# A change to a kernel

A Trainium2 kernel in raw Bass. Each change is traced through the code before it is run; then its result is given, and at the end why.

## The inputs

From the reference program:

~~~python
D_MODEL = 1024
BATCH = 1
SEQ = 256
DEPTH = 1
ATT_HEADS = 16
ATT_KV_HEADS = 2
ATT_HEAD_DIM = 64
WINDOW = 128
ROPE_DIM = ATT_HEAD_DIM // 4
ROPE_THETA = 500000.0
ML_HEADS = 8
ML_QK_DIM = 64
ML_V_DIM = 128
ML_CHUNK = 64
GATE_CAP = 15.0
PEER_HEADS = 8
PEER_KEY_DIM = 128
N_KEYS = 128
N_EXPERTS = N_KEYS * N_KEYS
PEER_TOPK = 16
PEER_TOKEN_BLOCK = 128
EPS = 1e-6
ATT_Q_W = ATT_HEADS * ATT_HEAD_DIM
ATT_KV_W = ATT_KV_HEADS * ATT_HEAD_DIM
ML_QK_W = ML_HEADS * ML_QK_DIM
ML_V_W = ML_HEADS * ML_V_DIM
IN_SPLITS = (ATT_Q_W, ATT_KV_W, ATT_KV_W, ML_QK_W, ML_QK_W, ML_V_W, ML_HEADS, ML_HEADS, ML_V_W, D_MODEL, D_MODEL)
IN_WIDTH = ATT_Q_W + 2 * ATT_KV_W + 2 * ML_QK_W + 2 * ML_V_W + 2 * ML_HEADS + 2 * D_MODEL
SB_HEADS = 8
SB_HEAD_DIM = 64
SB_WIDTH = SB_HEADS * SB_HEAD_DIM
Q_BLOCK = 128
HG_HEADS = 4
HG_KEY_DIM = 128
HG_VAL_DIM = 128
HG_KEY_WIDTH = HG_HEADS * HG_KEY_DIM
HG_WIDTH = HG_HEADS * HG_VAL_DIM
HG_CHUNK = 64
MIX_WIDTH = SB_WIDTH + HG_WIDTH
def setup_inputs(seed=0):
    out = dict(first_inputs(seed))
    for name, value in second_inputs(seed + 1).items():
        if name != "x":
            out[name + "_2"] = value
    return out
def setup_inputs(seed=0):
    import zlib
    import numpy as np
    out = dict(_drawn_inputs(seed))
    spreads = {}
    factors = {'ml_i_bias': 8.0,
     'q_norm_gain': 6.15,
     'k_norm_gain': 6.124,
     'attn_sinks': 28.399,
     'ml_out_norm_gain': 3.222,
     'norm1_g_2': 4.511,
     'q_norm_g_2': 25.824,
     'k_norm_g_2': 27.954,
     'lb_table_2': 3.214,
     'hg_norm_g_2': 8.0,
     'norm2_g_2': 13.508}
    for name, (base, spread) in spreads.items():
        noise = np.random.default_rng([zlib.crc32(name.encode()), seed]).standard_normal(out[name].shape)
        drawn = base * np.exp(spread * noise) if base else spread * noise
        out[name] = __import__('jax').numpy.asarray(drawn.astype(out[name].dtype))
    for name, factor in factors.items():
        out[name] = (out[name] * factor).astype(out[name].dtype)
    return out
~~~

## The kernel

This version passes the check below. Parts that the changes do not touch are left out, as marked.

~~~python
from contextlib import ExitStack
import numpy as np
import concourse.bass as bass
from concourse import mybir
F32 = mybir.dt.float32
R32 = mybir.dt.float32r
U32 = mybir.dt.uint32
I32 = mybir.dt.int32
ALU = mybir.AluOpType
ACT = mybir.ActivationFunctionType
AX = mybir.AxisListType.X
P = 128
S = 256
NB = S // P
D = 1024
KT = D // P
EPS = 1e-6
NEG = -1e30
AH, AKV, AD = 16, 2, 64
ROPE = AD // 4
RH = ROPE // 2
ROPE_THETA = 500000.0
MH, MQ, MV = 8, 64, 128
CAP = 15.0
# ... lines 25 to 28 left out
AK0 = AQ0 + AH * AD
AV0 = AK0 + AKV * AD
MQ0 = AV0 + AKV * AD
MK0 = MQ0 + MH * MQ
MV0 = MK0 + MH * MQ
MI0 = MV0 + MH * MV
MF0 = MI0 + MH
MO0 = MF0 + MH
# ... lines 37 to 39 left out
SH, SD = 8, 64
HH, HK, HV = 4, 128, 128
# ... lines 42 to 48 stand in the diff
W2N = 3 * SBW + 2 * HH * HK + 2 * HGW + 2 * D
CW = 512
LB = 3
# ... lines 52 to 54 left out
LOG_EXP = "natural_log_exp_and_others"
HALF = CW // 2
SLOTS = 2
# ... lines 58 to 67 left out
def build(nc, a, out):
    ctx = ExitStack()
    with ctx:
        def sb(name, shape, dt=F32):
            return ctx.enter_context(nc.sbuf_tensor(name, shape, dt))
        made = {}
        def sem(name):
# ... lines 75 to 81 stand in the diff
        w_hi = sb("w_hi", [P, 2, KT, HALF], R32)
        w_lo = sb("w_lo", [P, 2, KT, HALF], R32)
# ... lines 84 to 86 left out
        hT_lo = sb("hT_lo", [P, KT, S], R32)
        hT_hi = sb("hT_hi", [P, KT, S], R32)
# ... lines 89 to 91 left out
        ps = ctx.enter_context(nc.psum_tensor("ps", [P, 8, 512], F32))
        class Area:
            def __init__(self, at=0):
                self.at = at
            def take(self, *shape, dt=F32):
                n = int(np.prod(shape))
                v = (arena_r if dt == R32 else arena)[:, self.at:self.at + n]
                self.at += n
                assert self.at <= 23808, self.at
                if dt not in (F32, R32):
                    v = v.bitcast(dt)
                if len(shape) > 1:
                    names = "abcdef"[:len(shape)]
                    v = v.rearrange(f"p ({' '.join(names)}) -> p {' '.join(names)}",
                                    **{k: s for k, s in zip(names[1:], shape[1:])})
                return v
        ident = sb("ident", [P, P])
# ... lines 109 to 111 left out
        with ExitStack() as shared:
            restart64 = shared.enter_context(nc.sbuf_tensor("restart64", [P, HH * S], F32))
# ... lines 114 to 120 stand in the diff
        freq = sb("freq", [P, RH])
# ... lines 122 to 126 left out
        p1 = one.take(NB, AH * AD + 2 * AKV * AD + 2 * MH)
        at_gates = one.at
        sga = one.take(KT, S)
        sgm = one.take(KT, S)
        mo = one.take(NB, MH * MV)
# ... lines 132 to 136 left out
        at_q = one.at
        qT = one.take(KT, S)
        kT = one.take(AKV, S)
        at_att = one.at
# ... lines 141 to 143 left out
        wl = one.take(MH, 3, P)
        at_kd = one.at
        kd = one.take(NB, 2 * AKV * AD)
# ... lines 147 to 154 stand in the diff
        hmT_hi = Area(at_mq).take(KT, S, dt=R32)
        hmT_lo = Area(at_mva).take(KT, S, dt=R32)
        mixT_hi = Area(at_att).take(KT, S, dt=R32)
        mixT_lo = Area(at_att + KT * S).take(KT, S, dt=R32)
        def probs_of(k):
            b, _, n = ATT_GROUPS[k]
# ... lines 161 to 163 left out
        two = Area()
# ... lines 165 to 232 left out
        eps_col = sb("eps_col", [P, 1])
        sbgain = sb("sbgain", [P, 2])
        hgain = sb("hgain", [P, 1])
        lbt = sb("lbt", [P, 2, HH])
        lbs = sb("lbs", [P, 5, HH])
        hst2 = sb("hst2", [P, 3, NB, 2 * SH])
# ... lines 239 to 245 stand in the diff
        aT = sb("aT", [P, NB, MH])
        em = sb("em", [P, NB, MH])
        rows = sb("rows", [MH, 6, S])
        den = sb("den", [P, 4, NB, MH])
# ... lines 250 to 260 left out
        w1 = wview(a["w_in"])
        chunks = []
        halves = []
        def add_split(name, *views):
            for g in range(len(views)):
                halves.append((len(chunks), g))
# ... lines 267 to 273 stand in the diff
        NW1 = len(chunks)
        for nm in ("w_branch_attn", "w_branch_mlstm", "w_out"):
            for c in range(2):
                add_columns(nm, wview(a[nm]), c * CW)
        NML = NW1 + 2
# ... lines 279 to 286 left out
        for nm, c in w2_order:
# ... lines 288 to 290 left out
        for nm, t in (("branch_sb", 0), ("branch_hg", KU)):
# ... lines 292 to 306 left out
        unit = {half: 2 * u for u, half in enumerate(halves)}
# ... lines 308 to 310 left out
        FLAT = ("down", "branch_sb", "branch_hg")
# ... lines 312 to 315 left out
        for n, (nm, views) in enumerate(chunks):
            for g in range(len(views)):
                per_slot[n % SLOTS, g] = per_slot.get((n % SLOTS, g), 0) + 16
                loads[n, g] = per_slot[n % SLOTS, g]
# ... lines 320 to 363 stand in the diff
        REST0 = 14
# ... lines 365 to 377 left out
        def _(sp):
            for b in range(NB):
                sp.dma_start(xres[:, b, :], a["x"][b * P:(b + 1) * P, :]).then_inc(sem(f"x_loaded{b}"), 16)
            for n, (nm, views) in enumerate(chunks):
# ... lines 382 to 392 left out
                for g, v in enumerate(views):
                    m = n - SLOTS
                    if m >= 0:
                        for half in ((g,) if len(chunks[m][1]) == 2 else (0,)):
                            sp.wait_ge(sem("lo_ready"), unit[m, half] + 2)
                    if nm == "down":
                        to = raw_half(n, g).rearrange("p (r t) c -> p r (t c)", r=2)
                    elif nm in FLAT:
                        to = raw_half(n, g).rearrange("p t c -> p (t c)").rearrange("p (t c) -> p t c", c=CW)
                    else:
                        to = raw_half(n, g)[:, :, 0:v.shape[2]]
                    if n in (0, NPEER) and g == 0:
# ... lines 405 to 410 stand in the diff
                    sp.wait_ge(sem("x5_ready"), 2 * b + e + 1)
                    sp.dma_start(out[b * P:(b + 1) * P, es], xres[:, b, es]).then_inc(sem("stored"), 16)
            sp.wait_ge(sem("stored"), NB * 2 * 16)
        @block.gpsimd
        def _(pool):
            step = [0]
            def link(ins):
                step[0] += 1
                ins.then_inc(sem("pool_step"), 1)
                pool.wait_ge(sem("pool_step"), step[0])
# ... lines 421 to 477 left out
            for g in range(NB * PH):
                if g % PR == 0:
                    pool.wait_ge(sem("routed"), g // PR + 1)
                for k in range(TOPK):
                    if g:
                        pool.wait_ge(sem("row_free"), (g - 1) * TOPK + k + 1)
                    elif k == ARENA_ROWS:
                        pool.wait_ge(sem("unit_used"), unit[NPEER - 1, 1] + 2)
# ... lines 486 to 489 left out
                lower_parts(pool, n, g)
# ... lines 491 to 521 stand in the diff
            for b in range(NB):
# ... lines 523 to 537 stand in the diff
                ins.then_inc(sem("qk_turned"), 1)
            def attend(k):
# ... lines 540 to 549 left out
                    ins.then_inc(sem("att_done"), 1)
# ... lines 551 to 560 left out
                    ins.then_inc(sem("probs_turned"), 1)
                if k < NATT:
                    b, h0, n = ATT_GROUPS[k]
                    nk = P * (b + 1)
                    if k == 0:
                        pe.wait_ge(sem("qkT_ready"), NB)
# ... lines 567 to 569 left out
                    for i in range(n):
                        h = h0 + i
                        r = slice((h % 2) * AD, (h % 2 + 1) * AD)
                        ins = pe.matmul(ps[:, 4 + i % 2, (i // 2) * nk:(i // 2 + 1) * nk], qT[r, h // 2, b * P:(b + 1) * P],
                                        kT[r, h // (AH // AKV), 0:nk], start=True, stop=True)
# ... lines 575 to 581 stand in the diff
                                        start=True, stop=True)
                ins.then_inc(sem("gates_turned"), 1)
            def spread(_):
# ... lines 585 to 625 left out
            def turn_x2(i):
                pe.wait_ge(sem("x2_ready"), i + 1)
                for t in (2 * i, 2 * i + 1):
                    for b in range(NB):
# ... lines 630 to 642 stand in the diff
                for what, k in after1[i]:
# ... lines 644 to 840 left out
                        pe.wait_ge(sem("in_low"), LOW_X4 + 2)
# ... lines 842 to 848 left out
        def _(act):
            step = [0]
            def link(ins):
                step[0] += 1
# ... lines 853 to 861 stand in the diff
                act.wait_ge(sem(f"x_loaded{b}"), 16)
                link(act.activation(xn1[:, b, :], xres[:, b, :], ACT.Square, accum_out=ss[:, b:b + 1]))
                link(act.activation(ms[:, b:b + 1], ss[:, b:b + 1], ACT.Ln, scale=1.0 / D, bias=eps_col[:, 0:1]))
                act.activation(rr[:, b:b + 1], ms[:, b:b + 1], ACT.Exp, scale=-0.5).then_inc(sem("r_ready"), 1)
            upper_parts(act, 0, 0)
# ... lines 867 to 892 stand in the diff
                    ins = act.activation(mva[:, :, 4 * c + 2 * g:4 * c + 2 * g + 2, 0:MV], bank.rearrange("p (b h v) -> p b h v", b=NB, v=MV), ACT.Copy)
# ... lines 894 to 903 stand in the diff
                ins.then_inc(sem("p1_evac"), 1)
# ... lines 905 to 920 stand in the diff
                if 2 <= k < NATT + 2:
                    act.wait_ge(sem("probs_turned"), k - 1)
# ... lines 923 to 925 left out
                if k >= 3:
                    b, h0, n = ATT_GROUPS[k - 3]
                    act.activation(attT_hi[:, h0 // 2:(h0 + n) // 2, b * P:(b + 1) * P],
                                   ps[:, 3, 0:n * AD].rearrange("p (a b) -> p a b", b=P), ACT.Copy).then_inc(sem("att_hi"), 1)
                if k < NATT:
# ... lines 931 to 933 left out
                    for i in range(n):
# ... lines 935 to 943 stand in the diff
            def gate_rows(_):
                act.wait_ge(sem("gates_turned"), 1)
                act.activation(rows[:, 0:2, :], ps[0:MH, 3, :].rearrange("p (a b) -> p a b", a=2), ACT.Copy).then_inc(sem("rows_gates"), 1)
            def row_exp(_):
                act.wait_ge(sem("m_rows"), 1)
                act.activation(rows[:, 5, :], rows[:, 5, :], ACT.Exp, scale=-1.0).then_inc(sem("rows_ready"), 1)
            def spread(part):
                if part == 0:
                    act.wait_ge(sem("m_spread"), 1)
                    act.activation(aT[:], ps[:, 3, 0:NB * MH].rearrange("p (a b) -> p a b", a=NB), ACT.Copy)
# ... lines 954 to 961 stand in the diff
                    act.wait_ge(sem("num_done"), h + 1)
                    bank = ps[:, 6 + h % 2, 0:2 * (MV + 1)].rearrange("p (a b) -> p a b", a=2)
                    act.activation(hraw[:, :, h, :], bank, ACT.Copy)
                    for b in range(NB):
# ... lines 966 to 1005 stand in the diff
            def upper_x2(i):
                act.wait_ge(sem("in_turned"), TURNED_X2 + i + 1)
                for t in (2 * i, 2 * i + 1):
                    act.activation(hT_hi[:, t, :], ps[:, 4 + i, (t % 2) * S:(t % 2 + 1) * S], ACT.Copy, scale=gcol[:, 1, t:t + 1]).then_inc(sem("in_hi"), 1)
            def squares_x2(i):
                act.wait_ge(sem("x2_ready"), i + 1)
                for b in range(NB):
                    act.activation(sqx[:, b, i, :], xres[:, b, i * HALF:(i + 1) * HALF], ACT.Square, accum_out=ssq[:, b, i:i + 1]).then_inc(sem("x_sq"), 1)
# ... lines 1014 to 1082 left out
                               scale=gcol[:, 2, t:t + 1]).then_inc(sem("in_hi"), 1)
# ... lines 1084 to 1223 left out
                    act.activation(hT_hi[:, t, :], ps[:, 4 + i, (t % 2) * S:(t % 2 + 1) * S], ACT.Copy, scale=gcol[:, 3, t:t + 1]).then_inc(sem("in_hi"), 1)
# ... lines 1225 to 1270 left out
        def _(dve):
            step = [0]
            def link(ins):
                step[0] += 1
                ins.then_inc(sem("dve_step"), 1)
                dve.wait_ge(sem("dve_step"), step[0])
            for b in range(NB):
                dve.wait_ge(sem("r_ready"), b + 1)
                for c in range(2):
                    dve.tensor_scalar(xn1[:, b, c * CW:(c + 1) * CW], xres[:, b, c * CW:(c + 1) * CW], rr[:, b:b + 1], None,
# ... lines 1281 to 1289 stand in the diff
            flat = [ang[:, k, :, :].rearrange("p a b -> p (a b)") for k in range(4)]
# ... lines 1291 to 1295 left out
            link(dve.tensor_scalar(flat[2], flat[1], np.pi, -2 * np.pi, ALU.is_gt, ALU.mult))
# ... lines 1297 to 1352 stand in the diff
                m3 = mask_band[:, 1 - b:2, :].rearrange("p a b -> p (a b)").unsqueeze(1)
                x, a_ = probs_of(k), am[:, k % 3, :, :]
                dve.wait_ge(sem("scores"), k + 1)
                if k >= 3:
                    dve.wait_ge(sem("probs_turned"), k - 2)
# ... lines 1358 to 1389 left out
                dve.wait_ge(sem("wl_ready"), h + 1)
# ... lines 1391 to 1402 left out
            dve.tensor_tensor(den[:, 3, :, :], den[:, 2, :, :], ssn[:], ALU.mult).then_inc(sem("hm_var"), 1)
            dve.wait_ge(sem("hm_root"), 1)
# ... lines 1405 to 1410 left out
                ins.then_inc(sem("hm_tok"), 1)
# ... lines 1412 to 1426 stand in the diff
                t = slice(2 * k, 2 * k + 2)
                dve.tensor_tensor(mixT_lo[:, t, :], ps[:, 4 + k, :].rearrange("p (a b) -> p a b", a=2),
                                  mixT_hi[:, t, :].bitcast(F32), ALU.subtract).then_inc(sem("mixed"), 1)
            for k, (n, g) in enumerate(halves_of(NML, NO1)):
                t = slice(2 * k, 2 * k + 2)
                bank = ps[:, 4 + k, :].rearrange("p (a b) -> p a b", a=2)
                dve.wait_ge(sem("unit_used"), unit[n, g] + 2)
# ... lines 1434 to 1444 left out
                    dve.wait_ge(sem("in_hi"), HI_X2 + 2 * i + 2)
                    dve.scalar_tensor_tensor(out=hT_lo[:, t, :], in0=ps[:, 4 + i, (t % 2) * S:(t % 2 + 1) * S], scalar=gcol[:, 1, t:t + 1],
                                             in1=hT_hi[:, t, :].bitcast(F32), op0=ALU.mult, op1=ALU.subtract).then_inc(sem("in_low"), 1)
# ... lines 1448 to 1552 left out
                dve.wait_ge(sem("in_hi"), HI_X3 + KT * b + t // 2 * 2 + 2)
# ... lines 1554 to 1566 left out
                lower_x3(1, t).then_inc(sem("in_low"), 1)
# ... lines 1568 to 1630 left out
            def take(k):
                dve.wait_ge(sem("level_done"), k + 1)
                if k == NLEV:
                    ins = dve.tensor_copy(ATx, ps[:, 6, :].rearrange("p (h t) -> p h t", h=HH))
                else:
                    m = ident[:] if k == 0 else lev_mask[:, k - 1, :]
                    for b in range(NB):
                        ins = dve.copy_predicated(AT[:, b, :, :], m.bitcast(U32).unsqueeze(1).broadcast_to([P, HH, P]),
                                                  ps[:, 6 + b, :].rearrange("p (h t) -> p h t", h=HH))
                ins.then_inc(sem("level_taken"), 1)
                dve.wait_ge(sem("level_taken"), k + 1)
# ... lines 1642 to 1713 left out
                    dve.wait_ge(sem("in_hi"), HI_X4 + 2 * i + 2)
                    dve.scalar_tensor_tensor(out=hT_lo[:, t, :], in0=ps[:, 4 + i, (t % 2) * S:(t % 2 + 1) * S], scalar=gcol[:, 3, t:t + 1],
                                             in1=hT_hi[:, t, :].bitcast(F32), op0=ALU.mult, op1=ALU.subtract).then_inc(sem("in_low"), 1)
# ... lines 1717 to 1746 left out
def lay_out(inp):
    c = np.ascontiguousarray
    f = lambda k: np.asarray(inp[k])
    col = lambda v: v.reshape(KT, P).T
    rep = lambda v: np.broadcast_to(v, (P,) + v.shape)
    return {
# ... lines 1753 to 1755 left out
        "w_branch_mlstm": c(f("w_branch_mlstm")[0]),
# ... lines 1757 to 1763 stand in the diff
        "freq": c(rep(inv_freq())),
# ... lines 1765 to 1774 left out
        "sbgain": c(np.stack([np.tile(f(k)[0], 2) for k in ("q_norm_g_2", "k_norm_g_2")], 1)),
# ... lines 1776 to 1788 left out
~~~

## The check

Each version is built for the chip and then run in the instruction-level simulator with its race detector on. The run must end, and the outputs must be finite and agree with the reference within bounds. A version can fail by a data race, a semaphore race, a deadlock, NaN or inf, wrong values, a read of memory that it has not written, or a refusal by the build. The simulator fills memory that was never written with NaN and refuses most reads of bytes that still belong to an earlier tile. The race detector takes semaphore waits and drains, with what follows from them, as order. Queue order serves between TensorE's matmuls and transposes, except in the row-tile case below; on another engine it does not order a compute instruction's write after an earlier compute instruction's read, whatever the distance. It also counts as data races, when nothing orders them, two engines on one PSUM bank and 32-partition quadrant, reads included; two matmuls from different row tiles of one tiling mode into one bank and quadrant; and two Pool instructions in which different Q7 cores both read or both write the same 16 partitions, the cores being counted from each operand's start partition. A wait on an engine's compute instruction covers its earlier compute instructions. Most reads of SBUF or PSUM bytes last written under another tensor's name are refused, padding included.

## Change 1, to the kernel above

~~~diff
--- before.py
+++ after.py
@@ -42,7 +42,7 @@
 LEVELS = (1, 2, 4, 8, 16, 32, 64, 128)
 ATT_GROUPS = ((0, 0, 8), (0, 8, 8), (1, 0, 4), (1, 4, 4), (1, 8, 4), (1, 12, 4))
 NATT = len(ATT_GROUPS)
-ABANK = (3, 2, 0, 1)
+ABANK = (3, 0, 1, 2)
 SBW = SH * SD
 HGW = HH * HV
 FF = -(-8 * D // (3 * 256)) * 256
@@ -75,7 +75,7 @@
             if name not in made:
                 made[name] = ctx.enter_context(nc.semaphore(name))
             return made[name]
-        NSMALL = 9
+        NSMALL = 8
         with ExitStack() as shared:
             rows_w = shared.enter_context(nc.sbuf_tensor("rows_w", [P, 8, 2 * D], F32))
         ring = sb("ring", [P, SLOTS, KT, CW])
@@ -114,7 +114,9 @@
         sel = sb("sel", [P, MH, P])
         gcol = sb("gcol", [P, 4, KT])
         mlgain = sb("mlgain", [P, KT])
-        qkgain = sb("qkgain", [P, 2, AD])
+        qkgain = sb("qkgain", [P, 2, ROPE])
+        qkcol = sb("qkcol", [P, 2])
+        turn = sb("turn", [P, 4, 2, NB, RH])
         sinks = sb("sinks", [P, AH])
         ifbias = sb("ifbias", [P, 2, MH])
         pos_i = sb("pos_i", [P, NB], I32)
@@ -147,8 +149,10 @@
         at_junk = at_kd + PH * NKEY
         hjunk = Area(at_junk).take(P)
         xn1 = Area(at_wl).take(NB, D)
-        sq = Area(at_gates).take((AH + AKV) * AD)
-        rt = Area(at_gates + 2048).take(4, AH + AKV, RH)
+        first_hi = Area(at_q).take(KT, HALF + 2 * MH, dt=R32)
+        first_lo = Area(at_att).take(KT, HALF + 2 * MH, dt=R32)
+        sq = Area(at_gates).take(NB * HALF)
+        rt = Area(at_gates + 512).take(4, NB, 4, RH)
         pt = Area(at_gates + 3072).take(8, P)
         hraw = Area(at_q).take(NB, MH, MV + 1)
         hs = Area(at_wl).take(NB, MH, MV)
@@ -239,7 +243,7 @@
         ang = sb("ang", [P, 4, NB, RH])
         cs = sb("cs", [P, 2, NB, RH])
         posf = sb("posf", [P, NB])
-        hst = sb("hst", [P, 3, AH + AKV])
+        hst = sb("hst", [P, 3, 8])
         am = sb("am", [P, 3, 6, 8])
         ssn = sb("ssn", [P, NB, MH])
         gt = sb("gt", [P, 4, NB, MH])
@@ -267,7 +271,7 @@
             chunks.append((name, views))
         def add_columns(name, w, c0):
             add_split(name, *[w[:, :, c0 + g * HALF:c0 + (g + 1) * HALF] for g in range(2)])
-        add_split("kv", w1[:, :, AK0:MQ0], w1[:, :, MI0:MO0])
+        add_split("kv", w1[:, :, AK0:MQ0])
         for nm, c0, c1 in (("aq", AQ0, AK0), ("mq", MQ0, MK0), ("mk", MK0, MV0), ("mv", MV0, MI0), ("mo", MO0, GA0), ("gates", GA0, W1N)):
             for c in range(c0, c1, CW):
                 add_columns(nm, w1, c)
@@ -320,44 +324,54 @@
         def slot_sem(n, g):
             return sem(f"w_loaded{n % SLOTS}{'ab'[g]}")
         def raw_half(n, g):
-            half = ring[:, n % SLOTS, :, :].rearrange("p t c -> p (t c)")[:, g * KT * HALF:(g + 1) * KT * HALF]
+            half = ring[:, n % SLOTS, :, :].rearrange("p t c -> p (t c)")
+            if n == 0:
+                return half[:, 0:KT * (HALF + 2 * MH)].rearrange("p (t c) -> p t c", c=HALF + 2 * MH)
+            half = half[:, g * KT * HALF:(g + 1) * KT * HALF]
             return half.rearrange("p (t c) -> p t c", c=HALF)
         def split_units(n, g):
-            cols = HALF if chunks[n][0] in FLAT else chunks[n][1][g].shape[2]
+            cols = HALF if chunks[n][0] in FLAT else chunks[n][1][g].shape[2] + (2 * MH if n == 0 else 0)
             return [(unit[n, g] + v, slice(v * KU, (v + 1) * KU), cols) for v in range(2)]
+        def hi_of(n, u):
+            return w_hi[:, u // 2 % 2] if n else first_hi
+        def lo_of(n, u):
+            return w_lo[:, u // 2 % 2] if n else first_lo
         def upper_parts(act, n, g, first=0):
             for u, t, cols in split_units(n, g)[first:]:
                 if n in (0, NPEER) and g == 0 and t.start == 0:
                     act.wait_ge(sem(f"unit_loaded{n}"), 16)
                 else:
                     act.wait_ge(slot_sem(n, g), loads[n, g])
+                if n == 0 and t.start == 0:
+                    act.wait_ge(sem("gate_cols"), 16)
                 if u >= 4:
                     act.wait_ge(sem("unit_used"), u - 3)
-                act.activation(w_hi[:, u // 2 % 2, t, 0:cols], raw_half(n, g)[:, t, 0:cols], ACT.Copy).then_inc(sem("hi_ready"), 1)
+                act.activation(hi_of(n, u)[:, t, 0:cols], raw_half(n, g)[:, t, 0:cols], ACT.Copy).then_inc(sem("hi_ready"), 1)
                 if n == NPEER and g == 0 and first == 0:
                     break
         def lower_parts(pool, n, g):
             for u, t, cols in split_units(n, g):
                 pool.wait_ge(sem("hi_ready"), u + 1)
-                pool.tensor_tensor(w_lo[:, u // 2 % 2, t, 0:cols], raw_half(n, g)[:, t, 0:cols], w_hi[:, u // 2 % 2, t, 0:cols].bitcast(F32),
+                pool.tensor_tensor(lo_of(n, u)[:, t, 0:cols], raw_half(n, g)[:, t, 0:cols], hi_of(n, u)[:, t, 0:cols].bitcast(F32),
                                    ALU.subtract).then_inc(sem("lo_ready"), 1)
         def halves_of(first, last):
-            return [(n, g) for n in range(first, last) for g in range(2)]
+            return [(n, g) for n in range(first, last) for g in range(len(chunks[n][1]))]
         halves1 = halves_of(0, NPEER)
-        N1H = 2 * NW1
-        TURN = 9
-        ATT0 = 11
+        N1H = len(halves_of(0, NW1))
+        NQK = len(halves_of(0, 3))
+        TURN = 6
+        ATT0 = 8
         MEM0 = ATT0 + NATT + 3
         after1 = [[] for _ in halves1]
-        after1[3].append(("gate_rows", 0))
-        after1[5].append(("spread", 0))
+        after1[2].append(("gate_rows", 0))
+        after1[4].append(("spread", 0))
         after1[TURN].append(("turn_qk", 0))
-        after1[ATT0].append(("turn_qk", 1))
+        after1[TURN + 1].append(("turn_qk", 1))
         for k in range(NATT + 3):
             after1[ATT0 + k].append(("attend", k))
         for j in range(MH // 2 + 1):
             after1[MEM0 + j].append(("memory", j))
-        after1[N1H + 1].append(("turn_hm", 0))
+        after1[N1H - 1].append(("turn_hm", 0))
         BATCHES = SH // 2
         NLEV = len(LEVELS)
         LEV0 = 9
@@ -405,6 +419,10 @@
                         sp.dma_start(to[:, 0:KU, :], v[:, 0:KU, :]).then_inc(sem(f"unit_loaded{n}"), 16)
                         to, v = to[:, KU:KT, :], v[:, KU:KT, :]
                     sp.dma_start(to, v).then_inc(slot_sem(n, g), 16)
+                if n == 1:
+                    for t, v in (("ifbias", ifbias[:]), ("qkgain", qkgain[:]), ("qkcol", qkcol[:]), ("sinks", sinks[:]),
+                                 ("mlgain", mlgain[:]), ("sbgain", sbgain[:]), ("hgain", hgain[:]), ("lbt", lbt[:])):
+                        sp.dma_start(v, a[t]).then_inc(sem("small_loaded"), 16)
             for b in range(NB):
                 for e in range(2):
                     es = slice(e * CW, (e + 1) * CW)
@@ -491,31 +509,33 @@
         @block.tensor
         def _(pe):
             n_half = [0]
-            def begin_half(evac, first):
+            def begin_half(evac, first, apart=0):
                 h = n_half[0]
-                if h - first >= LB:
-                    pe.wait_ge(sem(evac), h - first - LB + 1)
+                if h - first >= LB + apart:
+                    pe.wait_ge(sem(evac), h - first - LB + 1 - apart)
+                elif h - first >= LB:
+                    pe.wait_ge(sem("qk_left"), h - first - LB + 1)
                 n_half[0] += 1
-                return ps[:, (h - first) % LB, :]
+                return ps[:, (h - first + (2 if apart else 0)) % LB, :]
             def split_half(n, g, tok, bank, x_hi=hT_hi, x_lo=hT_lo, mixed=None, fresh=None):
                 for u, ts, cols in split_units(n, g):
                     pe.wait_ge(sem("lo_ready"), u + 1)
                     if mixed is not None:
                         pe.wait_ge(sem("mixed"), mixed + ts.stop // 2)
-                    hi, lo = w_hi[:, u // 2 % 2], w_lo[:, u // 2 % 2]
+                    hi, lo = hi_of(n, u), lo_of(n, u)
                     for t in range(ts.start, ts.stop):
                         if fresh is not None:
                             pe.wait_ge(sem("in_low"), fresh + max(t + 1, 2))
                         for j in range(2):
                             js = slice(j * P, (j + 1) * P)
                             if tok:
-                                to = bank[:, j * cols:(j + 1) * cols]
+                                to = bank[:, j * cols:(j + 1) * cols] if n else ps[:, 2 + j, 0:cols]
                                 parts = ((x_hi[:, t, js], hi[:, t, 0:cols]), (x_hi[:, t, js], lo[:, t, 0:cols]), (x_lo[:, t, js], hi[:, t, 0:cols]))
                             else:
                                 to = bank[:, j * S:(j + 1) * S]
                                 parts = ((hi[:, t, js], x_hi[:, t, :]), (hi[:, t, js], x_lo[:, t, :]), (lo[:, t, js], x_hi[:, t, :]))
                             for e, (still, moving) in enumerate(parts):
-                                ins = pe.matmul(to, still, moving, start=(t == 0 and j == 0 and e == 0), stop=(t == KT - 1 and e == 2),
+                                ins = pe.matmul(to, still, moving, start=(t == 0 and (j == 0 or n == 0) and e == 0), stop=(t == KT - 1 and e == 2),
                                                 skip_group_check=True)
                     ins.then_inc(sem("unit_used"), 1)
             pe.wait_ge(sem("ident_ready"), 1)
@@ -523,15 +543,15 @@
                 for t in range(KT):
                     if t % (KT // 2) == 0:
                         pe.wait_ge(sem("xn_ready"), 2 * b + t // (KT // 2) + 1)
-                    ins = pe.transpose(ps[:, t // 2, (t % 2) * S + b * P:(t % 2) * S + (b + 1) * P], xn1[:, b, t * P:(t + 1) * P], ident[:])
+                    ins = pe.transpose(ps[:, 4 + t // 2, (t % 2) * S + b * P:(t % 2) * S + (b + 1) * P], xn1[:, b, t * P:(t + 1) * P], ident[:])
                     if b and t % 2:
                         ins.then_inc(sem("in_turned"), 1)
             def turn_qk(b):
-                pe.wait_ge(sem("qk_rotated"), b + 1)
+                pe.wait_ge(sem("qk_rotated"), 1)
                 if b:
                     pe.wait_ge(sem("qkT_ready"), b)
                 else:
-                    pe.wait_ge(sem("wl_ready"), MH)
+                    pe.wait_ge(sem("wl_masked"), 1)
                 for j in range(10):
                     src = p1[:, b, j * P:(j + 1) * P] if j < 8 else kd[:, b, (j - 8) * P:(j - 7) * P]
                     ins = pe.transpose(ps[:, 4 + j // 4, (j % 4) * P:(j % 4 + 1) * P], src, ident[:])
@@ -575,7 +595,7 @@
                     ins.then_inc(sem("scores"), 1)
             def gate_rows(_):
                 pe.wait_ge(sem("gates_tok"), 1)
-                pe.wait_ge(sem("in_low"), KT)
+                pe.wait_ge(sem("qk_left"), 1)
                 for k in range(2):
                     for b in range(NB):
                         ins = pe.matmul(ps[0:MH, 3, k * S + b * P:k * S + (b + 1) * P], gt[:, k, b, :], ident[:],
@@ -630,13 +650,13 @@
                         ins = pe.transpose(ps[:, 4 + i, (t % 2) * S + b * P:(t % 2) * S + (b + 1) * P], xres[:, b, t * P:(t + 1) * P], ident[:])
                 ins.then_inc(sem("in_turned"), 1)
             do = {"turn_qk": turn_qk, "attend": attend, "gate_rows": gate_rows, "spread": spread, "memory": memory, "turn_hm": turn_hm}
-            for i, (n, g) in enumerate(halves1[0:2 * NML]):
+            for i, (n, g) in enumerate(halves1[0:N1H + 4]):
                 if i < N1H:
-                    split_half(n, g, chunks[n][0] in ("aq", "kv", "mv", "mo"), begin_half("p1_evac", 0), fresh=None if i else 0)
+                    split_half(n, g, chunks[n][0] in ("aq", "kv", "mv", "mo"), begin_half("p1_evac", 0, NQK), fresh=None if i else 0)
                 else:
                     k = i - N1H
                     if k:
-                        pe.wait_ge(sem("p1_evac"), N1H + k - 3)
+                        pe.wait_ge(sem("p1_evac"), N1H + k - 3 - NQK)
                     else:
                         pe.wait_ge(sem("att_split"), NATT)
                     split_half(n, g, False, ps[:, ABANK[k], :], attT_hi, attT_lo)
@@ -853,9 +873,9 @@
                 ins.then_inc(sem("act_step"), 1)
                 act.wait_ge(sem("act_step"), step[0])
             act.dma_start(gcol[:], a["gcol"]).then_inc(sem("gain_loaded"), 16)
-            for n, (t, v) in enumerate((("mlgain", mlgain[:]), ("qkgain", qkgain[:]), ("sinks", sinks[:]),
-                         ("ifbias", ifbias[:]), ("pos", pos_i[:]), ("freq", freq[:]), ("sbgain", sbgain[:]), ("hgain", hgain[:]), ("lbt", lbt[:]))):
-                act.dma_start(v, a[t]).then_inc(sem("small_loaded"), 16)
+            act.dma_start(raw_half(0, 0)[:, :, HALF:HALF + 2 * MH], w1[:, :, MI0:MO0]).then_inc(sem("gate_cols"), 16)
+            for t, v in (("pos", pos_i[:]), ("freq", freq[:])):
+                act.dma_start(v, a[t]).then_inc(sem("pos_loaded"), 16)
             act.preload_act_table_set(LOG_EXP)
             act.wait_ge(sem("ident_ready"), 1)
             for b in range(NB):
@@ -867,26 +887,29 @@
             act.wait_ge(sem("gain_loaded"), 16)
             for t in range(KT):
                 act.wait_ge(sem("in_turned"), t // 2 + 1)
-                act.activation(hT_hi[:, t, :], ps[:, t // 2, (t % 2) * S:(t % 2 + 1) * S], ACT.Copy, scale=gcol[:, 0, t:t + 1]).then_inc(sem("in_hi"), 1)
-            upper_parts(act, 0, 1)
+                act.activation(hT_hi[:, t, :], ps[:, 4 + t // 2, (t % 2) * S:(t % 2 + 1) * S], ACT.Copy, scale=gcol[:, 0, t:t + 1]).then_inc(sem("in_hi"), 1)
+            upper_parts(act, *halves1[1])
             act.wait_ge(sem("masks_ready"), 1)
             act.wait_ge(sem("small_loaded"), NSMALL * 16)
             seen = [chunks[n][0] for n in range(N2)]
             def leave1(n, g):
-                h = 2 * n + g
+                h = unit[n, g] // 2
                 nm = chunks[n][0]
                 c = seen[:n].count(nm)
                 act.wait_ge(sem("unit_used"), unit[n, g] + 2)
-                bank = ps[:, h % LB, :]
+                bank = ps[:, (h + 2) % LB, :]
                 col = c * CW + g * HALF
                 by_block = bank.rearrange("p (b c) -> p b c", b=NB)
+                if nm == "kv":
+                    act.activation(p1[:, :, AV0:MQ0], ps[:, 2:4, AKV * AD:HALF], ACT.Copy)
+                    act.activation(p1[:, :, MQ0:MQ0 + 2 * MH], ps[:, 2:4, HALF:HALF + 2 * MH], ACT.Copy).then_inc(sem("gates_left"), 1)
+                    act.activation(sq[:, 0:NB * AKV * AD].rearrange("p (b c) -> p b c", b=NB), ps[:, 2:4, 0:AKV * AD],
+                                   ACT.Square).then_inc(sem("qk_squared"), 1)
+                    return
                 if nm == "aq":
-                    ins = act.activation(p1[:, :, col:col + HALF], by_block, ACT.Copy)
-                elif nm == "kv" and g == 0:
-                    ins = act.activation(p1[:, :, AK0:MQ0], by_block, ACT.Copy)
-                elif nm == "kv":
-                    ins = act.activation(p1[:, :, MQ0:MQ0 + 2 * MH], bank[:, 0:NB * 2 * MH].rearrange("p (b c) -> p b c", b=NB), ACT.Copy)
-                elif nm in ("mq", "mk"):
+                    act.activation(sq, bank, ACT.Square).then_inc(sem("qk_squared"), 1)
+                    return
+                if nm in ("mq", "mk"):
                     dst = mqT if nm == "mq" else mkT
                     ins = act.activation(dst[:, 2 * g:2 * g + 2, :], bank.rearrange("p (a b) -> p a b", a=2), ACT.Copy)
                 elif nm == "mv":
@@ -894,10 +917,6 @@
                 elif nm == "mo":
                     ins = act.activation(mo[:, :, col:col + HALF], by_block, ACT.Copy)
                 else:
-                    if h < N1H - 2:
-                        act.wait_ge(sem("probs_turned"), min(NATT, 4 + (h - (N1H - 8)) // 2))
-                    else:
-                        act.wait_ge(sem("att_done"), NATT)
                     dst = sga if c < 2 else sgm
                     t = 4 * (c % 2) + 2 * g
                     ins = act.activation(dst[:, t:t + 2, :], bank.rearrange("p (a b) -> p a b", a=2), ACT.Sigmoid)
@@ -905,16 +924,21 @@
             def sines(_):
                 act.wait_ge(sem("angles"), 1)
                 act.activation(cs[:], ang[:, 2:4, :, :], ACT.Sin).then_inc(sem("sines"), 1)
+                act.wait_ge(sem("gates_raw"), 1)
+                act.activation(gt[:, 2:4, :, :], gt[:, 0:2, :, :], ACT.Tanh, scale=1.0 / CAP).then_inc(sem("gates_tanh"), 1)
                 act.preload_act_table_set(LOG_EXP)
-            def qk_root(b):
-                act.wait_ge(sem("qk_ms"), b + 1)
-                link(act.activation(hst[:, 1, :], hst[:, 0, :], ACT.Ln))
-                act.activation(hst[:, 2, :], hst[:, 1, :], ACT.Exp, scale=-0.5).then_inc(sem("qk_root"), 1)
+            def qk_root(i):
+                act.wait_ge(sem("qk_ms"), i + 1)
+                n = NB * (4 if i else AKV)
+                link(act.activation(hst[:, 1, 0:n], hst[:, 0, 0:n], ACT.Ln, scale=1.0 / AD, bias=eps_col[:, 0:1]))
+                act.activation(hst[:, 2, 0:n], hst[:, 1, 0:n], ACT.Exp, scale=-0.5).then_inc(sem("qk_root"), 1)
             def turn_qk(b):
                 act.wait_ge(sem("qk_turned"), b + 1)
                 for j in range(2):
-                    act.activation(qT[:, 4 * j:4 * j + 4, b * P:(b + 1) * P], ps[:, 4 + j, :].rearrange("p (a b) -> p a b", a=4), ACT.Copy)
-                act.activation(kT[:, :, b * P:(b + 1) * P], ps[:, 6, 0:S].rearrange("p (a b) -> p a b", a=2), ACT.Copy).then_inc(sem("qkT_ready"), 1)
+                    act.activation(qT[:, 4 * j:4 * j + 4, b * P:(b + 1) * P], ps[:, 4 + j, :].rearrange("p (a b) -> p a b", a=4), ACT.Copy,
+                                   scale=qkcol[:, 0:1])
+                act.activation(kT[:, :, b * P:(b + 1) * P], ps[:, 6, 0:S].rearrange("p (a b) -> p a b", a=2), ACT.Copy,
+                               scale=qkcol[:, 1:2]).then_inc(sem("qkT_ready"), 1)
             def attend(k):
                 if k >= 3:
                     act.wait_ge(sem("att_done"), k - 2)
@@ -935,9 +959,6 @@
                         act.activation(x[:, i, :], x[:, i, :], ACT.Exp, bias=a_[:, 1, i:i + 1], accum_out=a_[:, 2, i:i + 1])
                     act.activation(a_[:, 4, 0:n], a_[:, 3, 0:n], ACT.Exp).then_inc(sem("exps"), 1)
             def gates_soft(_):
-                act.wait_ge(sem("gates_raw"), 1)
-                act.activation(gt[:, 2:4, :, :], gt[:, 0:2, :, :], ACT.Tanh, scale=1.0 / CAP).then_inc(sem("gates_tanh"), 1)
-                act.preload_act_table_set(LOG_EXP)
                 act.wait_ge(sem("gates_cap"), 1)
                 link(act.activation(gt[:, 2, :, :], gt[:, 1, :, :], ACT.Exp, scale=-1.0))
                 act.activation(gt[:, 3, :, :], gt[:, 2, :, :], ACT.Ln, bias=1.0).then_inc(sem("gates_soft"), 1)
@@ -954,8 +975,7 @@
                     link(act.activation(em[:], ps[:, 3, NB * MH:2 * NB * MH].rearrange("p (a b) -> p a b", a=NB), ACT.Copy))
                     act.wait_ge(sem("wl_masked"), 1)
                 for h in ((0, 1, 2), (3, 4, 5), (6, 7))[part]:
-                    act.activation(wl[:, h, 0, :], wl[:, h, 0, :], ACT.Exp, bias=aT[:, 0, h:h + 1])
-                    act.activation(wl[:, h, 1, :], ps[:, 4 + h // 2, (h % 2) * S + P:(h % 2 + 1) * S], ACT.Exp, bias=aT[:, 0, h:h + 1])
+                    act.activation(wl[:, h, 0:2, :], wl[:, h, 0:2, :], ACT.Exp, bias=aT[:, 0, h:h + 1])
                     act.activation(wl[:, h, 2, :], wl[:, h, 2, :], ACT.Exp, bias=aT[:, 1, h:h + 1]).then_inc(sem("wl_ready"), 1)
             def memory(j):
                 for h in (2 * j - 2, 2 * j - 1):
@@ -966,40 +986,42 @@
                         ins = act.activation(hjunk, bank[:, b, 0:MV], ACT.Square, accum_out=ssn[:, b, h:h + 1])
                         link(ins)
                     act.sem_inc(sem("num_evac"), 1)
+            def hm_root(_):
+                act.preload_act_table_set(LOG_EXP)
+                act.wait_ge(sem("hm_var"), 1)
+                link(act.activation(den[:, 2, :, :], den[:, 3, :, :], ACT.Ln, scale=1.0 / MV, bias=eps_col[:, 0:1]))
+                act.activation(den[:, 2, :, :], den[:, 2, :, :], ACT.Exp, scale=-0.5).then_inc(sem("hm_root"), 1)
             def mo_gate(_):
-                act.wait_ge(sem("p1_evac"), N1H - 8)
+                act.wait_ge(sem("p1_evac"), N1H - 8 - NQK)
                 act.activation(mo, mo, ACT.Sigmoid).then_inc(sem("mo_ready"), 1)
             act1 = [[] for _ in halves1]
+            act1[0].append((sines, 0))
             act1[1].append((gates_soft, 0))
-            act1[2].append((sines, 0))
-            act1[3].append((gate_rows, 0))
-            act1[4].append((row_exp, 0))
+            for i in range(NQK):
+                act1[i].append((qk_root, i))
+            act1[2].append((gate_rows, 0))
+            act1[3].append((row_exp, 0))
             for part in range(3):
-                act1[6 + part].append((spread, part))
-            act1[8].append((qk_root, 0))
-            act1[10].append((qk_root, 1))
+                act1[5 + part].append((spread, part))
             act1[TURN].append((turn_qk, 0))
-            act1[ATT0].append((turn_qk, 1))
+            act1[TURN + 1].append((turn_qk, 1))
             for k in range(NATT + 3):
                 act1[ATT0 + k].append((attend, k))
             act1[MEM0 - 1].append((mo_gate, 0))
             for j in range(1, MH // 2 + 1):
                 act1[MEM0 + j].append((memory, j))
+            act1[MEM0 + MH // 2 + 1].append((hm_root, 0))
             for i, (n, g) in enumerate(halves1[0:N1H]):
                 leave1(n, g)
                 upper_parts(act, *halves1[i + 2])
                 for part, k in act1[i]:
                     part(k)
-            act.preload_act_table_set(LOG_EXP)
-            act.wait_ge(sem("hm_var"), 1)
-            link(act.activation(den[:, 2, :, :], den[:, 3, :, :], ACT.Ln, scale=1.0 / MV, bias=eps_col[:, 0:1]))
-            act.activation(den[:, 2, :, :], den[:, 2, :, :], ACT.Exp, scale=-0.5).then_inc(sem("hm_root"), 1)
-            for n, g in halves_of(NW1 + 1, NML):
-                upper_parts(act, n, g)
             for t in range(KT):
                 act.wait_ge(sem("in_turned"), TURNED_HM + t // 2 + 1)
                 act.activation(hmT_hi[:, t, :], ps[:, 4 + t // 2, (t % 2) * S:(t % 2 + 1) * S], ACT.Copy,
                                scale=mlgain[:, t:t + 1]).then_inc(sem("in_hi"), 1)
+            for n, g in halves_of(NW1 + 1, NML):
+                upper_parts(act, n, g)
             def upper_mix1(k):
                 act.wait_ge(sem("mixed_sum"), k + 1)
                 act.activation(mixT_hi[:, 2 * k:2 * k + 2, :], ps[:, 4 + k, :].rearrange("p (a b) -> p a b", a=2), ACT.Copy).then_inc(sem("mixed_hi"), 1)
@@ -1281,9 +1303,9 @@
                                       ALU.mult).then_inc(sem("xn_ready"), 1)
             for t in range(KT):
                 dve.wait_ge(sem("in_hi"), t // 2 * 2 + 2)
-                dve.scalar_tensor_tensor(out=hT_lo[:, t, :], in0=ps[:, t // 2, (t % 2) * S:(t % 2 + 1) * S], scalar=gcol[:, 0, t:t + 1],
+                dve.scalar_tensor_tensor(out=hT_lo[:, t, :], in0=ps[:, 4 + t // 2, (t % 2) * S:(t % 2 + 1) * S], scalar=gcol[:, 0, t:t + 1],
                                          in1=hT_hi[:, t, :].bitcast(F32), op0=ALU.mult, op1=ALU.subtract).then_inc(sem("in_low"), 1)
-            dve.wait_ge(sem("small_loaded"), NSMALL * 16)
+            dve.wait_ge(sem("pos_loaded"), 2 * 16)
             link(dve.tensor_copy(posf[:], pos_i[:]))
             for b in range(NB):
                 link(dve.tensor_scalar(ang[:, 0, b, :], freq[:], posf[:, b:b + 1], None, ALU.mult))
@@ -1297,56 +1319,73 @@
             link(dve.tensor_tensor(flat[1], flat[1], flat[2], ALU.add))
             link(dve.tensor_scalar(flat[2], flat[1], PI_IN, -PI_IN, ALU.min, ALU.max))
             dve.tensor_scalar(flat[3], flat[0], PI_IN, -PI_IN, ALU.min, ALU.max).then_inc(sem("angles"), 1)
-            dve.wait_ge(sem("p1_evac"), 2)
-            mif = p1[:, :, AV0 + AKV * AD:AV0 + AKV * AD + 2 * MH]
+            dve.wait_ge(sem("small_loaded"), NSMALL * 16)
+            dve.wait_ge(sem("gates_left"), 1)
+            mif = p1[:, :, MQ0:MQ0 + 2 * MH]
             for k in range(2):
                 ins = dve.tensor_tensor(gt[:, k, :, :], mif[:, :, k * MH:(k + 1) * MH], ifbias[:, k:k + 1, :].broadcast_to([P, NB, MH]), ALU.add)
             ins.then_inc(sem("gates_raw"), 1)
+            for first in (0, AD):
+                dve.memset(qkcol[first:first + ROPE, :], 1.0)
+            dve.wait_ge(sem("sines"), 1)
+            for k, (wave, side) in enumerate(((0, 0), (1, 1), (0, 1), (1, 0))):
+                ins = dve.tensor_tensor(turn[:, k, :, :, :], cs[:, wave, :, :].unsqueeze(1).broadcast_to([P, 2, NB, RH]),
+                                        qkgain[:, :, side * RH:(side + 1) * RH].unsqueeze(2).broadcast_to([P, 2, NB, RH]), ALU.mult)
+            link(ins)
+            def qk_squares(i):
+                n = NB * (4 if i else AKV)
+                dve.wait_ge(sem("qk_squared"), i + 1)
+                dve.tensor_reduce(hst[:, 0, 0:n], sq[:, 0:n * AD].rearrange("p (h d) -> p h d", d=AD), AX, ALU.add).then_inc(sem("qk_ms"), 1)
+            def qk_rotate(i):
+                n = 4 if i else AKV
+                bank = ps[:, (i + 2) % LB, :].rearrange("p (b c) -> p b c", b=NB) if i else ps[:, 2:4, 0:AKV * AD]
+                first = (i - 1) * HALF if i else AK0
+                to = p1[:, :, first:first + n * AD].rearrange("p b (h d) -> p b h d", d=AD)
+                dve.wait_ge(sem("qk_root"), i + 1)
+                root = hst[:, 2, 0:NB * n].rearrange("p (b h) -> p b h", b=NB)
+                dve.tensor_tensor(to, bank.rearrange("p b (h d) -> p b h d", d=AD), root.unsqueeze(3).broadcast_to([P, NB, n, AD]),
+                                  ALU.mult).then_inc(sem("qk_left"), 1)
+                dve.wait_ge(sem("qk_left"), i + 1)
+                x1, x2 = to[:, :, :, 0:RH], to[:, :, :, RH:ROPE]
+                for k, x in enumerate((x1, x2, x2, x1)):
+                    ins = dve.tensor_tensor(rt[:, k, :, 0:n, :], x, turn[:, k, 0 if i else 1, :, :].unsqueeze(2).broadcast_to([P, NB, n, RH]), ALU.mult)
+                link(ins)
+                dve.tensor_tensor(x1, rt[:, 0, :, 0:n, :], rt[:, 1, :, 0:n, :], ALU.subtract)
+                ins = dve.tensor_tensor(x2, rt[:, 2, :, 0:n, :], rt[:, 3, :, 0:n, :], ALU.add)
+                if i == 0:
+                    link(ins)
+                    kdv = kd.rearrange("p b (h two d) -> p b h two d", two=2, d=AD)
+                    for two in range(2):
+                        ins = dve.tensor_copy(kdv[:, :, :, two, :], to)
+                return ins
+            qk_squares(0)
             dve.wait_ge(sem("gates_tanh"), 1)
             dve.tensor_scalar(gt[:, 0:2, :, :], gt[:, 2:4, :, :], CAP, None, ALU.mult).then_inc(sem("gates_cap"), 1)
+            qk_rotate(0)
+            qk_squares(1)
             dve.wait_ge(sem("gates_soft"), 1)
             dve.tensor_scalar(gt[:, 1, :, :], gt[:, 3, :, :], -1.0, None, ALU.mult).then_inc(sem("gates_tok"), 1)
+            qk_rotate(1)
+            qk_squares(2)
+            qk_rotate(2)
             dve.wait_ge(sem("rows_gates"), 1)
             link(dve.tensor_tensor_scan(rows[:, 2, :], ones[0:MH, 0:1].broadcast_to([MH, S]), rows[:, 1, :], 0.0, ALU.mult, ALU.add))
             link(dve.tensor_tensor(rows[:, 3, :], rows[:, 0, :], rows[:, 2, :], ALU.subtract))
             link(dve.tensor_tensor_scan(rows[:, 4, :], rows[:, 3, :], rows[:, 3, :], 0.0, ALU.max, ALU.max))
             link(dve.tensor_tensor(rows[:, 5, :], rows[:, 2, :], rows[:, 4, :], ALU.add))
             dve.tensor_scalar(rows[:, 4, :], rows[:, 4, :], -1.0, None, ALU.mult).then_inc(sem("m_rows"), 1)
+            qk_squares(3)
+            qk_rotate(3)
+            qk_squares(4)
+            qk_rotate(4).then_inc(sem("qk_rotated"), 1)
             dve.wait_ge(sem("m_spread"), 1)
             mi3 = mask_inc[:].unsqueeze(1)
             for j in range(4):
                 bank = ps[:, 4 + j, :].rearrange("p (h b c) -> p h b c", h=2, b=2)
+                dve.tensor_copy(wl[:, 2 * j:2 * j + 2, 1, :], bank[:, :, 1, :])
                 dve.tensor_tensor(wl[:, 2 * j:2 * j + 2, 0, :], bank[:, :, 0, :], mi3.broadcast_to([P, 2, P]), ALU.add)
                 ins = dve.tensor_tensor(wl[:, 2 * j:2 * j + 2, 2, :], bank[:, :, 1, :], mi3.broadcast_to([P, 2, P]), ALU.add)
             ins.then_inc(sem("wl_masked"), 1)
-            dve.wait_ge(sem("p1_evac"), 6)
-            NH = AH + AKV
-            for b in range(NB):
-                qk = p1[:, b, 0:NH * AD]
-                qk3 = qk.rearrange("p (h d) -> p h d", d=AD)
-                sq3 = sq.rearrange("p (h d) -> p h d", d=AD)
-                link(dve.tensor_tensor(sq, qk, qk, ALU.mult))
-                link(dve.tensor_reduce(hst[:, 0, :], sq3, AX, ALU.add))
-                dve.tensor_scalar(hst[:, 0, :], hst[:, 0, :], 1.0 / AD, EPS, ALU.mult, ALU.add).then_inc(sem("qk_ms"), 1)
-                dve.wait_ge(sem("qk_root"), b + 1)
-                link(dve.tensor_tensor(qk3, qk3, hst[:, 2, :].unsqueeze(2).broadcast_to([P, NH, AD]), ALU.mult))
-                dve.tensor_tensor(qk3[:, 0:AH, :], qk3[:, 0:AH, :], qkgain[:, 0:1, :].broadcast_to([P, AH, AD]), ALU.mult)
-                link(dve.tensor_tensor(qk3[:, AH:NH, :], qk3[:, AH:NH, :], qkgain[:, 1:2, :].broadcast_to([P, AKV, AD]), ALU.mult))
-                if b == 0:
-                    dve.wait_ge(sem("sines"), 1)
-                x1, x2 = qk3[:, :, 0:RH], qk3[:, :, RH:ROPE]
-                co = cs[:, 0, b:b + 1, :].broadcast_to([P, NH, RH])
-                si = cs[:, 1, b:b + 1, :].broadcast_to([P, NH, RH])
-                dve.tensor_tensor(rt[:, 0, :, :], x1, co, ALU.mult)
-                dve.tensor_tensor(rt[:, 1, :, :], x2, si, ALU.mult)
-                dve.tensor_tensor(rt[:, 2, :, :], x2, co, ALU.mult)
-                link(dve.tensor_tensor(rt[:, 3, :, :], x1, si, ALU.mult))
-                dve.tensor_tensor(x1, rt[:, 0, :, :], rt[:, 1, :, :], ALU.subtract)
-                link(dve.tensor_tensor(x2, rt[:, 2, :, :], rt[:, 3, :, :], ALU.add))
-                kk = p1[:, b, AK0:AV0].rearrange("p (h d) -> p h d", d=AD)
-                kdv = kd[:, b, :].rearrange("p (h two d) -> p h two d", two=2, d=AD)
-                dve.tensor_copy(kdv[:, :, 0, :], kk)
-                dve.tensor_copy(kdv[:, :, 1, :], kk).then_inc(sem("qk_rotated"), 1)
             def scores_in(k):
                 b, h0, n = ATT_GROUPS[k]
                 nk = P * (b + 1)
@@ -1412,15 +1451,14 @@
             def gate_att(k):
                 bank = ps[:, ABANK[k], :].rearrange("p (a b) -> p a b", a=2)
                 n, g = halves1[N1H + k]
-                dve.wait_ge(sem("p1_evac"), N1H)
+                dve.wait_ge(sem("p1_evac"), N1H - NQK)
                 dve.wait_ge(sem("unit_used"), unit[n, g] + 2)
                 link(dve.tensor_tensor(bank, bank, sga[:, 2 * k:2 * k + 2, :], ALU.mult))
-            gate_att(0)
             for t in range(KT):
                 dve.wait_ge(sem("in_hi"), HI_HM + t // 2 * 2 + 2)
                 dve.scalar_tensor_tensor(out=hmT_lo[:, t, :], in0=ps[:, 4 + t // 2, (t % 2) * S:(t % 2 + 1) * S], scalar=mlgain[:, t:t + 1],
                                          in1=hmT_hi[:, t, :].bitcast(F32), op0=ALU.mult, op1=ALU.subtract).then_inc(sem("in_low"), 1)
-            for k in range(1, 4):
+            for k in range(4):
                 gate_att(k)
             def mix_low(k):
                 dve.wait_ge(sem("mixed_hi"), k + 1)
@@ -1757,7 +1795,8 @@
         "w_out": c(f("w_out")[0]),
         "gcol": c(np.stack([col(f(k)[0]) for k in ("norm1_gain", "norm2_gain", "norm1_g_2", "norm2_g_2")], 1)),
         "mlgain": c(col(f("ml_out_norm_gain")[0])),
-        "qkgain": c(rep(np.stack([f("q_norm_gain")[0], f("k_norm_gain")[0]]))),
+        "qkgain": c(rep(np.stack([f("q_norm_gain")[0], f("k_norm_gain")[0]])[:, 0:ROPE])),
+        "qkcol": c(np.stack([np.tile(f(k)[0], 2) for k in ("q_norm_gain", "k_norm_gain")], 1)),
         "sinks": c(rep(f("attn_sinks")[0])),
         "ifbias": c(rep(np.stack([f("ml_i_bias")[0], f("ml_f_bias")[0]]))),
         "pos": c(f("positions").reshape(NB, P).T.astype(np.int32)),
~~~

### Trace

**Step 1. Hunks in order.**
- ABANK becomes (3, 0, 1, 2). NSMALL is 8. qkgain shrinks to [P,2,ROPE]; qkcol and turn are new.
- first_hi and first_lo (8×272 words each) sit at at_q and at_att. sq is 512 words; rt is 256 words at at_gates+512. hst has 8 columns.
- Chunk "kv" becomes one half. raw_half, split_units, hi_of and lo_of special-case n == 0; gate columns arrive on `gate_cols`.
- N1H, NQK, TURN, ATT0 and the after1 places move.
- SP issues eight small loads after chunk 1.
- PE: begin_half gets `apart`, kv writes banks 2 and 3, first transposes use banks 4–7, and the turn_qk and gate_rows waits change.
- ACT: pos_loaded, a new leave1, Tanh moved into sines, qk_root per half, scaled turn_qk, wl exps, hm_root moved, upper_parts after hmT_hi.
- DVE: q/k norm and rotation per half, wl block 1 copied from PSUM, gate_att(0) moved later.
- lay_out: qkgain is cut, qkcol added.

**Step 2. Numbering.** Halves are kv 0, aq 1–4, mq 5–6, mk 7–8, mv 9–12, mo 13–16, gates 17–24. So N1H = 25, NQK = 5, ATT0 = 8, MEM0 = 17. `p1_evac` rises only from half 5, so half h gives value h−4, and the total is 20.

**Step 3. Do the rotating banks get reused early?** Bank is (h+2)%3.
- Half 0 uses 2 (and 3), halves 1 and 2 use 0 and 1. Half 3 reuses 2 and waits `qk_left` ≥ 1; half 4 reuses 0 at ≥ 2; half 5 bank 1 at ≥ 3; half 7 bank 0 at ≥ 5.
- Half 8 reuses bank 1, last held by half 5, and waits p1_evac ≥ 8−3+1−5 = 1, which is half 5. Half 24 uses bank 2, last held by 21, and waits for 17 = 21−4.
- ACT also reads banks 2 and 3 for V, gates and squares, but qk_left #1 follows `dve.wait_ge(sem("qk_root"), i + 1)`, and qk_root(0) follows those reads on ACT, so the wait covers them.
- Later halves: k = 1 goes to bank 0 (last half 22, value 18) and waits 25+1−3−5 = 18. k = 2 and 3 wait 19 and 20 for banks 1 and 2. Each matches.

**Step 4. Bank 3 and banks 4–7.** gate_rows writes bank 3 after `qk_left` ≥ 1. Its dropped in_low wait is met by half 0, whose fresh=0 path waits up to in_low 8. That same wait releases banks 4–7 from the first transposes. turn_qk(0) used to wait for wl_ready because ACT read banks 4–7; those reads are now DVE's, before `wl_masked`, which PE waits on. No two engines meet there.

**Step 5. kv's loads and matmul.** `raw_half(0, 0)` is 2176 of the slot's 4096 words. SP fills columns 0–255, ACT's DMA columns 256–271: disjoint. upper_parts waits unit_loaded0, then `gate_cols`, then slot_sem for unit 1. Chunk 2 reuses the slot after lo_ready ≥ 2, since len(views) is 1 and half 0 is chosen. N = 272 fits one bank, and start fires for each j because the outputs are different banks. Half 1 uses w_hi[1] and half 2 w_hi[0]; half 3 waits unit_used 3 and 4, which are half 1.

**Step 6. Arena overlaps.** first_hi ends at at_q+2176, inside qT and kT (2560). ACT writes qT only after qk_turned, later on PE than half 0. first_lo spans at_att+0..2175. What lines 141–143 place there is left out; mixT_lo at at_att+2048 hints at long tensors, but the start of wl cannot be formed here. That remains unproved.

**Step 7. Does sq or rt race?** ACT rewrites sq in leave1(i+1), after qk_root(i) waited `qk_ms` ≥ i+1, the reduce that read sq. DVE rewrites rt in rotate(i) after qk_root, which needs the reduce issued after rotate(i−1); that wait covers its reads. hst[2] is rewritten by ACT only after qk_ms i+1, issued behind rotate(i−1)'s product. Ln's rewrite of hst[1] follows a qk_ms whose DVE predecessor waited for the prior Exp. In-place x1 and x2 writes follow link(ins) on the four products.

**Step 8. sga and sgm without the removed waits.** probs_turned and att_done waits disappear from leave1. attend(k) now runs at i = 8..16, and attend(8) waits att_done ≥ 6; attend(7) waits probs_turned ≥ 6. Gates leave from i = 17, after both on the same queue, with the waits executed. rt and sq were finished before qk_rotated, which reaches ACT through qk_turned.

**Step 9. Deadlock around the small parts.**
- i = 0: ACT waits angles, incs sines, waits gates_raw. DVE gives angles, then gates_raw (gates_left already given), then waits sines: met. Squares(0) and gates_tanh follow; ACT's qk_root(0) takes qk_ms 1.
- i = 1: DVE gives gates_cap, rotate(0), squares(1), then waits gates_soft; ACT runs gates_soft before qk_root(1). No cycle.
- i = 2: qk_root(2) precedes gate_rows; DVE's rotate(2) precedes its rows_gates wait.
- i = 3: m_rows comes before squares(3); ACT takes qk_root(3), then row_exp.
- i = 4: PE's spread needs rows_ready from i = 3; DVE gives rotate(4), then waits m_spread. It closes.

**Step 10. The tail.** PE runs turn_hm after half 24, before the branch halves. It needs hm_tok, hence hm_root, which ACT issues at i = 22 after memory(4) at 21. ACT's loop has prepared halves 25 and 26; 27 and 28 follow hmT_hi, whose in_turned PE has already given. gate_att(0) after hmT_lo holds nothing PE needs earlier on a printed line.

**Step 11. Values.** The turn pairs (0,0), (1,1), (0,1), (1,0) give x1·cos·g1 − x2·sin·g2 and x2·cos·g2 + x1·sin·g1. Index 1 (key gain) serves i = 0. qkcol carries the gain of dims 16–63 per 64 partitions; memset at partitions 0–15 and 64–79 keeps rotated dims at 1. kT has two copies of d on partitions, matching the tile. Squares carry 1/64 and eps in Ln. For wl block 1, Exp with bias aT[0] is unchanged in value.

**Step 12. New operands and loads.** Eight DMAs meet NSMALL = 8; pos_loaded has two. memset of qkcol follows small_loaded, and ACT's read follows qk_rotated. Each DVE product takes at most one PSUM input. ACT and DVE read across two banks within their free dimensions. SBUF growth is about +4 words a partition (−96+128+2−30).

**Step 13. Hidden counters.** Hidden PE or DVE lines might wait p1_evac by old numbers; none is printed. No verdict rests there.

**Step 14. Weighing.** No printed line gives a fault. The riskiest new access is PE's half 3 into bank 2 while q/k values are still read from PSUM; `pe.wait_ge(sem("qk_left"), h - first - LB + 1)` closes it. The forecast is a pass, with the unseen arena offsets and hidden waits as residue.

Verdict before the run: it passes the check (chance of passing: 80 in 100).

### Result

The version passed the check. It also gave the right result on a Trainium2 chip.

## Why change 1 passed

A near version read memory that it had not written, or went out of bounds:

~~~text
RuntimeError: Attempt to read data for sbuf tensor hst (id: 53) accessed memory that's partially uninitialized
~~~

From that version to this one:

~~~diff
--- before.py
+++ after.py
@@ -930,6 +930,7 @@
             def qk_root(i):
                 act.wait_ge(sem("qk_ms"), i + 1)
-                link(act.activation(hst[:, 1, :], hst[:, 0, :], ACT.Ln, scale=1.0 / AD, bias=eps_col[:, 0:1]))
-                act.activation(hst[:, 2, :], hst[:, 1, :], ACT.Exp, scale=-0.5).then_inc(sem("qk_root"), 1)
+                n = NB * (4 if i else AKV)
+                link(act.activation(hst[:, 1, 0:n], hst[:, 0, 0:n], ACT.Ln, scale=1.0 / AD, bias=eps_col[:, 0:1]))
+                act.activation(hst[:, 2, 0:n], hst[:, 1, 0:n], ACT.Exp, scale=-0.5).then_inc(sem("qk_root"), 1)
             def turn_qk(b):
                 act.wait_ge(sem("qk_turned"), b + 1)
~~~

The easiest place to break is the scratch `hst`, now `[P, 3, 8]` and filled in pieces. For i = 0, `n = NB * (4 if i else AKV)` is 2 × 2 = 4, so `qk_squares(0)` writes only `hst[:, 0, 0:4]`. Columns 4 to 7 are first written by `qk_squares(1)`, where n = 8.

ACT's `qk_root(0)` comes before that. In the near version it read `hst[:, 0, :]`, all 8 columns, 4 of them never written. The message names `hst` and says "partially uninitialized"; the read is this first Ln, since it comes before the Exp and the differing lines change nothing else. Here Ln and Exp use `0:n` with the same formula, and `qk_rotate(0)` takes `hst[:, 2, 0:NB * n]`, again 4 columns. Later passes use all 8, written by their own reduce.

The rule comes from the check's statement and the message: the checker refuses most reads of bytes never written, and it refused this one. In the near version the four extra results would not have been consumed by `qk_rotate(0)`; no run of it on a chip is shown.

PSUM reuse holds through `pe.wait_ge(sem("qk_left"), h - first - LB + 1)`, since each `qk_left` follows DVE's read of the bank, and ACT's earlier reads precede `qk_root` on its queue.

The trace in hindsight. The forecast was right. Steps 3, 7 and 9 carried it: bank reuse, scratch reuse and the wait order between ACT and DVE all recount correctly. Step 7 tested only the order of writes to `hst`, never the widths, so it passed over the near version's fault: 4 columns written against 8 columns held. Step 12 checked new operands without matching these either. Step 6 left the start of `wl` against `first_lo` open, and step 13 left hidden `p1_evac` waits open, both on left-out lines; the pass settles them for the simulator, and the chip gave the right result.

To carry over. When a scratch tensor is reused by passes of different widths, compare the columns that the first, narrower pass writes with the columns that each other engine reads in that pass, besides checking the order of the accesses.
